# A change to a kernel

A Trainium2 kernel in raw Bass. Each change is traced through the code before it is run; then its result is given, and at the end why.

## The inputs

From the reference program:

~~~python
D_MODEL = 2048
BATCH = 1
SEQ = 256
DEPTH = 1
D_RNN = 2048
RNN_HEADS = 16
RNN_BLOCK = D_RNN // RNN_HEADS
CONV_WIDTH = 4
LRU_C = 8.0
MLA_HEADS = 16
Q_LORA = 512
KV_LORA = 512
QK_NOPE = 128
QK_ROPE = 64
V_HEAD = 128
ROPE_THETA = 10000.0
Q_BLOCK = 128
PEER_HEADS = 8
N_KEYS = 128
N_EXPERTS = N_KEYS * N_KEYS
D_KEY = 256
PEER_TOPK = 16
PEER_CHUNK = 128
DN_ALPHA = (2.0 * DEPTH) ** 0.25
DN_BETA = (8.0 * DEPTH) ** -0.25
LN_EPS = 1e-5
RMS_EPS = 1e-6
IN_WIDTHS = (D_RNN, D_RNN, Q_LORA, KV_LORA, QK_ROPE, D_MODEL, D_MODEL)
IN_COLS = sum(IN_WIDTHS)
IN_SPLITS = tuple(int(v) for v in np.cumsum(IN_WIDTHS)[:-1])
kernel_name = "hybrid_rglru_mla_peer_deepnorm_adaln"
~~~

The reference program's inputs, by name, type and shape:

~~~text
x: float32 [1, 256, 2048]
c: float32 [1, 2048]
positions: int32 [1, 256]
w_ada: float32 [1, 2048, 12288]
b_ada: float32 [1, 12288]
w_in: float32 [1, 2048, 9280]
conv_w: float32 [1, 4, 2048]
conv_b: float32 [1, 2048]
w_rg_a: float32 [1, 16, 128, 128]
b_rg_a: float32 [1, 2048]
w_rg_x: float32 [1, 16, 128, 128]
b_rg_x: float32 [1, 2048]
rg_lambda: float32 [1, 2048]
w_rnn_out: float32 [1, 2048, 2048]
q_norm_g: float32 [1, 512]
w_uq: float32 [1, 512, 3072]
kv_norm_g: float32 [1, 512]
w_ukv: float32 [1, 512, 4096]
w_mla_out: float32 [1, 2048, 2048]
w_o: float32 [1, 2048, 2048]
ln1_g: float32 [1, 2048]
ln1_b: float32 [1, 2048]
peer_wq: float32 [1, 2048, 2048]
peer_keys: float32 [1, 2, 128, 128]
peer_u: float32 [1, 16384, 2048]
peer_v: float32 [1, 16384, 2048]
ln2_g: float32 [1, 2048]
ln2_b: float32 [1, 2048]
~~~

## The kernel

This version passes the check below. Parts that the changes do not touch are left out, as marked.

~~~python
import math
from contextlib import ExitStack
import numpy as np
import concourse.bass as bass
from concourse import mybir
F32 = mybir.dt.float32
F32R = mybir.dt.float32r
U32 = mybir.dt.uint32
I32 = mybir.dt.int32
ALU = mybir.AluOpType
ACT = mybir.ActivationFunctionType
AX_X = mybir.AxisListType.X
P = 128
D = 2048
S = 256
NT = S // P
KT = D // P
HEADS = 16
RANK = 512
LT = RANK // P
NOPE, ROPE, VH = 128, 64, 128
CONV = 4
PH, NK, TOPK = 8, 128, 16
EXPERTS = PH * TOPK
ALPHA = 2.0 ** 0.25
LN_EPS, RMS_EPS = 1e-5, 1e-6
SM_SCALE = (NOPE + ROPE) ** -0.5
GELU_C, GELU_S = 0.044715, 2.0 * math.sqrt(2.0 / math.pi)
C_XR, C_GR, C_QC, C_KVC = 0, D, 2 * D, 2 * D + RANK
C_KR = C_KVC + RANK
C_GRNN = C_KR + ROPE
C_GMLA = C_GRNN + D
NORM_ROWS = ("ln1_g", "ln1_b", "ln2_b", "ln2_g")
UNIT = 2048
# ... lines 35 to 41 stand in the diff
K_ID, K_MASK, K_ROT, K_IOTA, K_INVF, K_ONES, K_END = 0, 128, 512, 640, 656, 657, 785
def constants():
    c = np.zeros((P, K_END), np.float32)
    c[:, K_ID:K_ID + P] = np.eye(P)
    tri = np.where(np.arange(P)[None, :] <= np.arange(P)[:, None], 0.0, -1e30)
    c[:, K_MASK:K_MASK + P] = tri
    c[:, K_MASK + 2 * P:K_MASK + 3 * P] = tri
    half = ROPE // 2
    for o in (0, ROPE):
        for m in range(half):
            c[o + m + half, K_ROT + o + m] = -1.0
            c[o + m, K_ROT + o + half + m] = 1.0
    c[:, K_IOTA:K_IOTA + TOPK] = np.arange(TOPK)
    freq = np.float32(10000.0) ** (-np.arange(0, ROPE, 2, dtype=np.float32) / np.float32(ROPE))
    c[:, K_INVF] = np.concatenate([freq] * 4)
    c[:, K_ONES:K_ONES + P] = 1.0
    return c
IN_COLS = [C_QC, C_KVC] + [c + 512 * g for g in range(4) for c in (C_XR, C_GR)]
IN_COLS += [C_GRNN + 512 * g for g in range(4)] + [C_GMLA + 512 * g for g in range(4)]
def unit_rows(w, cols, width=512):
    v = w.reshape(4, 4, P, w.shape[1])
    u = np.stack([v[:, :, :, c:c + width] for c in cols])
    return np.ascontiguousarray(u.transpose(0, 1, 3, 2, 4)).reshape(len(cols) * 4 * P, 4 * width)
def columns_of(*vectors):
    return np.ascontiguousarray(np.concatenate([np.reshape(v, (-1, P)) for v in vectors]).T)
def layouts(a):
    w_in, w_ada = a["w_in"][0], a["w_ada"][0]
    first = w_ada[:, :2 * D].reshape(2, RING, 2, P, 2, 4, 512).transpose(5, 0, 1, 3, 2, 4, 6)
    uq = a["w_uq"][0].reshape(LT, P, HEADS, NOPE + ROPE)
    ukv = a["w_ukv"][0].reshape(LT, P, HEADS, NOPE + VH)
    kr = w_in[:, C_KR:C_KR + ROPE].reshape(KT, P, ROPE).transpose(1, 0, 2)
# ... lines 73 to 79 stand in the diff
        "w_in_u": unit_rows(w_in, IN_COLS), "w_gr_u": unit_rows(w_in, (C_GR, C_GR + 256), 256),
        "w_kr": np.concatenate([kr, kr], axis=2).reshape(P, KT * 2 * ROPE),
        "w_uqr": uq[:, :, :, NOPE:].transpose(1, 0, 2, 3).reshape(P, LT * HEADS * ROPE),
        "w_uq_h": uq[:, :, :, :NOPE].transpose(2, 1, 0, 3).reshape(HEADS * P, LT * NOPE),
        "w_uk_h": ukv[:, :, :, :NOPE].transpose(2, 1, 0, 3).reshape(HEADS * P, LT * NOPE),
        "w_uv_p": ukv[:, :, :, NOPE:].reshape(LT, P, HEADS // 2, 2 * VH).transpose(2, 1, 0, 3).reshape(HEADS // 2 * P, LT * 2 * VH),
        "w_rg": gates.transpose(1, 0, 3, 2, 4).reshape(4 * 2 * P, 4 * P),
        "keysT": a["peer_keys"][0].transpose(2, 0, 1).reshape(P, 2 * NK),
    }
    for n in ("w_rnn_out", "w_mla_out", "w_o", "peer_wq"):
        out[n + "_u"] = unit_rows(a[n][0], wide)
    for n in ("ln1_g", "ln1_b", "ln2_g", "ln2_b", "peer_u", "peer_v"):
        out[n] = a[n]
    return {n: np.ascontiguousarray(v) for n, v in out.items()}
DOTS_STEPS, TOPK_STEPS = 12, 25
class Chain:
    def __init__(self, eng, sem):
        self.eng, self.sem, self.base, self.n = eng, sem, 0, 0
# ... lines 98 to 103 left out
    def enter(self, i, first, per):
        self.kept, self.per = self.base + self.n, per
        self.base, self.n = i * per + (self.kept - first * per), 0
# ... lines 107 to 109 left out
def build(nc, t, out):
    with ExitStack() as ctx:
        def sem(name):
            return ctx.enter_context(nc.semaphore(name))
        with nc.sbuf_tensor("front", [P, FRONT], F32) as front, nc.sbuf_tensor("arena", [P, ARENA], F32) as arena:
            pass
        split = {n: ctx.enter_context(nc.sbuf_tensor(f"split_{n}", [P, words], F32R)) for n, words in (
            ("ring", RING * UNIT), ("f0", 2 * D), ("between0", 2 * D), ("pada", 2 * D), ("ht", KT * S), ("w0", 4096), ("w1", 4096), ("between1", 2048),
            ("hg", KT * S), ("g0", KT * S), ("between2", KT * S), ("ot", KT * S))}
        ps = ctx.enter_context(nc.psum_tensor("ps", [P, 8, 512], F32))
        R_RING, R_MODS, R_PADA = 0, 8192, 16384
        R_HT, R_WORK, R_HG, R_G, R_OT, R_SM = 0, 4096, 14336, 18432, 26624, 30720
        def at(off, n):
            return arena[:, off:off + n]
# ... lines 124 to 132 left out
        ring = [infront(R_RING + UNIT * s, UNIT) for s in range(RING)]
        ring3 = [r.rearrange("p (t c) -> p t c", t=4) for r in ring]
        mods = [infront(R_MODS + D * i, D) for i in range(4)]
        pada = [infront(R_PADA + D * i, D) for i in range(2)]
        hT = at3(R_HT, KT, S)
        acc = at(R_G + KT * S, 2 * D).rearrange("p (j h c) -> p j h c", j=4, h=2)
        early_flat = [at(R_HG, D), at(R_HG + D, D), mods[0], pada[0], pada[1], mods[1]]
        early_w = [p.rearrange("p (t c) -> p t c", t=4) for p in early_flat]
# ... lines 141 to 143 left out
        ones = cst[:, K_ONES:K_ONES + P]
# ... lines 145 to 151 left out
        cact = at(small(16), 16)
# ... lines 153 to 172 left out
        W = R_WORK
        qcT, kvT = at3(W, LT, S), at3(W + 1024, LT, S)
        cosT, sinT, krT = (at(W + o, S) for o in (2048, 2304, 2560))
        qkn = [at(W + 2816 + 2 * S * i, 2 * S) for i in range(2)]
        uqr = at3(R_G, LT, HEADS * ROPE)
        o_qr, o_qrs = R_G + 4096, R_G + 6144
        vv = [at3(R_OT + S * h, NT, VH) for h in range(HEADS)]
        sc = at(W + 4352, 384)
        pT = at3(W + 4736, 3, P)
        sq2 = [at3(W + 5120, LT, S), at3(W + 6144, LT, S)]
        rs2 = [at(W + 7168, S), at(W + 7424, S)]
        pt = [at(W + 7680 + S * i, S) for i in range(5)]
        krraw = at(W + 8960, S)
        rt = at(W + 9600, S)
        uq_flat = [at(W + 5120 + 512 * b, LT * NOPE) for b in range(2)]
        uk_flat = [at(W + 6144 + 512 * b, LT * NOPE) for b in range(2)]
        uv_flat = at(W + 7168, LT * 2 * VH)
        uq = [w.rearrange("p (k c) -> p k c", k=LT) for w in uq_flat]
        uk = [w.rearrange("p (k c) -> p k c", k=LT) for w in uk_flat]
# ... lines 192 to 197 stand in the diff
        o_acc2 = R_MODS + 4096
        ada_raw2 = [at(W + 1024 * i, 1024) for i in range(4)]
        XR, GR = R_MODS + 4096, R_MODS + 5120
        XC, RR, II, TP = (R_PADA + 1024 * i for i in range(4))
        GT = W + 8192
        wg_flat = [at(R_G + 3072 + 512 * k, 512) for k in range(2)]
        wg = at(R_G + 3072, 1024).rearrange("p (g h c) -> p g h c", g=2, h=4)
        def quad(off, j):
            return infront(off + S * j, S)
        x1 = [at(W + D * i, D) for i in range(NT)]
        h2 = [at(W + 2 * D + D * i, D) for i in range(NT)]
        keysT = at3(W + 8448, 2, P)
        stage, cand, onehot = at(W + 9216, 2 * NK), at3(W + 9472, TOPK, TOPK), at3(W + 9728, 2 * TOPK, TOPK)
        tk = [R_SM + 2 + K_MASK]
        def tk_at(n):
# ... lines 213 to 218 left out
        wo_t = [at(R_OT + 1024 * b, 1024) for b in range(2)]
        S_HT, S_HG, S_OT, S_MIX = (
            (split[h][:, :], split[l][:, :], off) for h, l, off in (
                ("f0", "ht", R_HT), ("w1", "hg", R_HG), ("ht", "ot", R_OT), ("w1", "g0", R_G)))
# ... lines 223 to 229 left out
        whi = [split["pada"][:, UNIT * i:UNIT * (i + 1)] for i in range(2)]
        wlo = [split["ring"][:, UNIT * i:UNIT * (i + 1)] for i in range(RING)]
        reused = [pada[1], mods[0], at(R_G, D), at(R_G + D, D)]
        wslot = ring + [pada[0]] + reused + [at(R_G + 3 * D, D), mods[3]] + reused + [pada[0]]
# ... lines 234 to 237 left out
        ln2 = [at(R_G + 2 * D, D), at(R_OT, D)]
        ln_t = at(R_OT + D, D)
        norm_rows = arena[0:4, R_G + 2 * D:R_G + 3 * D]
        zeros = colA
        zeros4 = zeros.unsqueeze(1).to_broadcast([P, 4, P])
        qT = [at3(R_G + KT * S + 1024 * i, 4, S) for i in range(2)]
        uslot = [at(R_HG, D), at(R_HG + D, D), mods[1], mods[2]] + ring
        vslot = [at(R_G + 3 * D, D)] + reused + [pada[0], at(R_HT, D), at(R_HT + D, D)]
        first_u = (0, 1, 2, 3, 4, 5, 6, 7, 0, 1, 2, 3, 4, 5, 6, 7)
        diag = [at(W + 8192 + P * i, P) for i in range(8)]
        in_cst, in_par, in_pos, in_xT, in_kr = (sem(n) for n in ("in_cst", "in_par", "in_pos", "in_xT", "in_kr"))
        in_ring = [sem(f"in_ring{i}") for i in range(RING)]
        in_head = [sem(f"in_head{i}") for i in range(2)]
        in_wg, in_x2, in_ln1, in_rows, in_keys = (sem(n) for n in ("in_wg", "in_x2", "in_ln1", "in_rows", "in_keys"))
        rows_need, rows_ok, ln2_rows_ok = (sem(n) for n in ("rows_need", "rows_ok", "ln2_rows_ok"))
        in_ln_cols = sem("in_ln_cols")
        in_wq = {u: sem(f"in_wq{u}") for u in (4, 5, 6, 7, 8, 9, 10, 15)}
# ... lines 255 to 260 stand in the diff
        mod_used, col_ok = sem("mod_used"), sem("col_ok")
        in_u = [sem(f"in_u{i}") for i in range(8)]
        in_v = [sem(f"in_v{i}") for i in range(8)]
        dve_s, act_s, pool_s = sem("dve_self"), sem("act_self"), sem("pool_self")
        rope_ok = sem("rope_ok")
        pool_gate, dve_gate = sem("pool_gate"), sem("dve_gate")
        ada_used = sem("ada_used")
        sigc_ok, y_need, y_ok = (sem(n) for n in ("sigc_ok", "y_need", "y_ok"))
        r_ok, sin_ok = sem("angles_ok"), sem("sin_ok")
        acc_ok, modc_done, hT_ok = (sem(n) for n in ("acc_ok", "modc_done", "hT_ok"))
        unit_used, out_act, out_dve = (sem(n) for n in ("unit_used", "out_act", "out_dve"))
        kr_done, kr_out, krot_done, kr_ok = (sem(n) for n in ("kr_done", "kr_out", "krot_done", "kr_ok"))
        sq_ok, ssq_done, std_ok, lat_ok = (sem(n) for n in ("sq_ok", "ssq_done", "std_ok", "lat_ok"))
        in_uqr, q_done, q_out, q_rot, q_rotout = (sem(n) for n in ("in_uqr", "q_done", "q_out", "q_rot", "q_rotout"))
        h_qk, h_qkout, h_v, h_vout = (sem(f"h_{n}") for n in ("qk", "qkout", "v", "vout"))
        h_s, h_neg, h_exp, h_p, h_t, h_tout, h_o, h_oout = (sem(f"h_{n}") for n in ("s", "neg", "exp", "p", "t", "tout", "o", "oout"))
        xc_ok, gates_done, gates_out, tanh_ok, sqrt_ok, gelu_in, gelu_ok, hg_ok, in_gate_ok = (sem(n) for n in (
            "xc_ok", "gates_done", "gates_out", "tanh_ok", "sqrt_ok", "gelu_in", "gelu_ok", "hg_ok", "in_gate_ok"))
        mod_done, mod_ok, mix_ok, mix_t, mix_hi = (sem(n) for n in ("mod_done", "mod_ok", "mix_ok", "mix_t", "mix_hi"))
        var_ok, std1_ok, h2T_done, h2T_out = (sem(n) for n in ("var_ok", "std1_ok", "h2T_done", "h2T_out"))
        sc_done, sc_out, stage_ok, best_ok, gexp_ok, topk_ok, zero_ok = (sem(n) for n in (
            "sc_done", "sc_out", "stage_ok", "best_ok", "gexp_ok", "topk_ok", "zero_ok"))
        shift_ok, norm_ok, norm1_ok = sem("shift_ok"), sem("norm_ok"), sem("norm1_ok")
        decay_ok = sem("decay_ok")
        whi_ok, wlo_ok, shi_ok, slo_ok = (sem(n) for n in ("whi_ok", "wlo_ok", "shi_ok", "slo_ok"))
        dots_done, z_ok, a_ok, diag_ok, pv_done, y_done = (sem(n) for n in ("dots_done", "z_ok", "a_ok", "diag_ok", "pv_done", "y_done"))
        ln2_ok, in_out = sem("ln2_ok"), sem("in_out")
        ada_v = t["w_ada"][0].rearrange("(t p) c -> p t c", p=P)
        block = ctx.enter_context(nc.Block())
        def psblock(b):
            return ps[:, 2 * (b % 2):2 * (b % 2) + 2, :]
# ... lines 292 to 327 stand in the diff
                b = h % 2
                sp.dma_start(uq_flat[b], t["w_uq_h"][h * P:(h + 1) * P, :]).then_inc(in_head[b], 16)
                sp.dma_start(uk_flat[b], t["w_uk_h"][h * P:(h + 1) * P, :]).then_inc(in_head[b], 16)
            def value_weights(m):
                sp.dma_start(uv_flat, t["w_uv_p"][m * P:(m + 1) * P, :]).then_inc(in_uv, 16)
            def gate_weights(g):
                for k in range(2):
                    sp.dma_start(wg_flat[k], t["w_rg"][(2 * g + k) * P:(2 * g + k + 1) * P, :]).then_inc(in_wg, 16)
            def unit_load(b, s):
                sp.wait_ge(unit_used, 4 * b + s - 3)
                sp.dma_start(ring[s], input_unit(b, s)).then_inc(in_ring[s], 16)
            sp.wait_ge(lat_ok, 2)
            for h in range(2):
                head_weights(h)
            value_weights(0)
            for s in range(RING):
                unit_load(B_XR + 2, s)
# ... lines 345 to 347 left out
            for h in range(HEADS):
# ... lines 349 to 353 left out
                b = B_XR + 3 + h // 2
# ... lines 355 to 359 left out
            for b in range(B_XR + 3 + HEADS // 2, B_RNN):
                for s in range(RING):
                    unit_load(b, s)
            with sp.Fori(0, 4) as g:
                units("w_rnn_out_u", g, g + B_RNN)
            sp.dma_start(at(W + 8448, 2 * NK), t["keysT"]).then_inc(in_keys, 16)
            with sp.Fori(0, 2) as g:
                units("w_mla_out_u", g, g + B_MLA)
            sp.wait_ge(mod_used, 8 * KT)
            sp.dma_start(at3(W, NT, D), t["x"][0].rearrange("(t p) c -> p t c", p=P)).then_inc(in_x2, 16)
            sp.dma_start(ln_cols, t["ln1_c"]).then_inc(in_ln_cols, 16)
            with sp.Fori(2, 4) as g:
                units("w_mla_out_u", g, g + B_MLA)
            sp.wait_ge(unit_used, 4 * (B_RNN + 4))
            for i, n in enumerate(("ln1_g", "ln1_b")):
                sp.dma_start(ln1[i], bass.AP(t[n].tensor, t[n].offset, [[0, P], [1, D]])).then_inc(in_ln1, 16)
            with sp.Fori(0, 4) as g:
                units("w_o_u", g, g + B_O)
            def query_weights(u, landed):
# ... lines 379 to 385 stand in the diff
                query_weights(s, in_ring[s])
            for u in (4, 5, 7, 8):
                query_weights(u, in_wq[u])
            sp.wait_ge(out_dve, 14)
            query_weights(6, in_wq[6])
            sp.wait_ge(unit_used, 4 * B_WQ + 5)
            query_weights(15, in_wq[15])
            for s in range(RING):
                sp.wait_ge(unit_used, 4 * B_WQ + s + 6)
                query_weights(11 + s, in_wq[5 + s])
            sp.wait_ge(sc_done, 4)
            for i, n in enumerate(NORM_ROWS):
                sp.dma_start(norm_rows[i:i + 1, :], t[n]).then_inc(in_rows, 16)
            for T in range(NT):
# ... lines 400 to 404 left out
        def _(pool):
# ... lines 406 to 417 left out
            with pool.Fori(0, 4) as n:
# ... lines 419 to 432 left out
            def index_group(ix, H, e):
                pool.sem_inc(pool_gate, 1)
                me.do(pool.tensor_copy(ix[:, e % 8:e % 8 + GROUP], arena[:, bass.ds(H * TOPK + (o_idx + e), GROUP)].bitcast(U32)))
                me.wait()
                pool.sem_inc(pool_gate, 1)
# ... lines 438 to 467 left out
            with pool.Fori(1, last - 2) as H:
# ... lines 469 to 502 left out
        def _(pe):
            def mm(o, l, r, start, stop, **k):
                return pe.matmul(o, l, r, start=start, stop=stop, skip_group_check=True, **k)
            pe.wait_ge(in_cst, 16)
            def unit(b, s):
                o = psblock(b).rearrange("p b (h c) -> p (b h) c", h=2)
                pe.wait_ge(in_ring[s], 16 * (b + SLOT_BASE))
                w = ring[s][:, 0:1024].rearrange("p (t c) -> p t c", t=4)
                for k in range(4):
                    kt = 4 * s + k
                    for m in (2, 3):
                        last = mm(o[:, m, :], w[:, k, (m - 2) * P:(m - 1) * P], hT[:, kt, :], kt == 0 and m % 2 == 0, kt == KT - 1)
                last.then_inc(unit_used, 1)
            def early_half(j):
                pe.wait_ge(in_head[j % 2], 16 * (j // 2 + 1))
                for k in range(4):
                    kt = 4 * j + k
                    for m in range(2):
# ... lines 521 to 541 stand in the diff
                for c in range(3 if j < 3 else 2):
                    early_unit(j, c)
                pe.wait_ge(in_kr, 16)
                for kt in range(4 * j, 4 * j + 4):
                    last = mm(ps[:, 4, 0:S], krw[:, kt, :], hT[:, kt, :], False, kt == KT - 1)
                if j < 3:
                    ada_columns(j + 1)
                    early_half(j)
            last.then_inc(kr_done, 1)
            early_unit(3, 2)
            early_half(3)
            pe.wait_ge(kr_out, 1)
            mm(ps[:, 4, 0:S], cst[:, K_ROT:K_ROT + P], krraw, True, True).then_inc(krot_done, 1)
            for i in range(2):
                pe.wait_ge(sq_ok, i + 1)
                for k in range(LT):
                    last = mm(ps[:, 6 + i, 0:S], ones, sq2[i][:, k, :], k == 0, k == LT - 1)
                last.then_inc(ssq_done, 1)
            pe.wait_ge(out_act, B_XR)
            unit(B_XR + 1, 0)
# ... lines 562 to 564 left out
            for g in range(4):
                if g == 1:
                    pe.wait_ge(std_ok, 2)
                for a in range(2):
                    for k in range(LT):
                        last = mm(ps[:, 4 + g, a * S:(a + 1) * S], uqr[:, k, (2 * g + a) * P:(2 * g + a + 1) * P], qcT[:, k, :], k == 0, k == LT - 1)
                last.then_inc(q_done, 1)
            unit(B_XR + 1, 1)
            for g in range(4):
                pe.wait_ge(q_out, g + 1)
                mm(ps[:, 4 + g, :], cst[:, K_ROT:K_ROT + P], at(o_qr + 512 * g, 512), True, True).then_inc(q_rot, 1)
            unit(B_XR + 1, 2)
            unit(B_XR + 1, 3)
            pe.wait_ge(q_rotout, 4)
            pe.wait_ge(lat_ok, 2)
            def queries(h):
                b = h % 2
                pe.wait_ge(in_head[b], 32 * (h // 2 + 2))
                if h and h % 4 == 0:
                    pe.wait_ge(col_ok, h // 4)
                for k in range(LT):
                    mm(ps[:, 4, 0:S], uq[b][:, k, 0:NOPE], qcT[:, k, :], k == 0, k == LT - 1)
                for k in range(LT):
                    last = mm(ps[:, 4, S:2 * S], uk[b][:, k, :], kvT[:, k, :], k == 0, k == LT - 1)
# ... lines 589 to 596 left out
                for k in range(LT):
                    last = mm(ps[:, 7, 0:2 * VH], kvT[:, k, T * P:(T + 1) * P], uv[:, k, :], k == 0, k == LT - 1)
# ... lines 599 to 606 left out
            def scores_of(h):
# ... lines 608 to 613 left out
                half = slice(h % 2 * ROPE, (h % 2 + 1) * ROPE)
                qro = at(o_qr + S * (h // 2), S)
                for T in range(NT):
                    o = ps[:, 5, T * P:(2 * T + 1) * P]
                    n = (T + 1) * P
                    mm(o, qn[:, T * P:(T + 1) * P], kn[:, 0:n], True, False)
                    last = mm(o, qro[half, T * P:(T + 1) * P], krT[half, 0:n], False, True)
                last.then_inc(h_s, 1)
            def values(h):
                pe.wait_ge(h_tout, h + 1)
                pe.wait_ge(h_vout, min(h + 2, HEADS))
                mm(ps[:, 7, S:S + P], vv[h][:, 0, :], pT[:, 0, :], True, True)
                mm(ps[:, 7, S + P:2 * S], vv[h][:, 0, :], pT[:, 1, :], True, False)
                mm(ps[:, 7, S + P:2 * S], vv[h][:, 1, :], pT[:, 2, :], False, True).then_inc(h_o, 1)
            def gate(g, k):
                if k == 0:
                    pe.wait_ge(in_wg, 32 * (g + 1))
                    pe.wait_ge(xc_ok, g + 1)
                    pe.wait_ge(out_act, 2 * g + B_XR + 2)
                else:
                    pe.wait_ge(gates_out, 2 * g + 1)
                for m in range(4):
                    last = mm(ps[:, 2 + m // 2, (m % 2) * S:(m % 2 + 1) * S], wg[:, k, m, :], quad(XC, m), True, True)
                last.then_inc(gates_done, 1)
            def mod_columns(src, part):
                for k in range(8):
                    last = mm(ps[:, 4, 8 * part + k:8 * part + k + 1], src[:, k * P:(k + 1) * P], ones[:, 0:1], True, True)
                last.then_inc(modc_done, 1)
            def head_unit(b, s):
# ... lines 643 to 649 left out
                for k in range(4):
                    kt = 4 * s + k
                    for m in range(0 if b >= B_G else 4):
                        cols = slice(m * P, (m + 1) * P)
                        mm(o[:, m, :], wh[k // 2][:, k % 2, cols], hi[:, kt, :], kt == 0 and m % 2 == 0, False)
                        mm(o[:, m, :], wh[k // 2][:, k % 2, cols], lo[:, kt, :], False, False)
                        last = mm(o[:, m, :], wl[:, k, cols], hi[:, kt, :], False, kt == KT - 1)
                    for T in range(NT if b >= B_G else 0):
                        rows, ot = slice(T * P, (T + 1) * P), psblock(b)[:, T, :]
                        mm(ot, hi[:, kt, rows], wh[k // 2][:, k % 2, :], kt == 0, False)
                        mm(ot, hi[:, kt, rows], wl[:, k, :], False, False)
                        last = mm(ot, lo[:, kt, rows], wh[k // 2][:, k % 2, :], False, kt == KT - 1)
                last.then_inc(unit_used, 1)
            for h in range(HEADS):
                g, n = h // 4, h % 4
                b, s = B_XR + 2 + h // 2, 2 * (h % 2)
# ... lines 666 to 689 left out
            def split_blocks(b0, src, evac, ready, first=0, rounds=2, between=None, behind=None):
                hi, lo = by_tile(src[0]), by_tile(src[1])
                with pe.Fori(first, rounds) as g:
                    for k2 in range(2):
# ... lines 694 to 697 left out
                        for s in range(RING):
# ... lines 699 to 702 left out
                            for k in range(4):
                                kt = 4 * s + k
                                start, end = kt == 0, kt == KT - 1
                                for T in range(NT):
                                    rows = slice(T * P, (T + 1) * P)
                                    mm(o[:, T, :], hi[:, kt, rows], wh[:, k, :], start, False)
                                    mm(o[:, T, :], hi[:, kt, rows], wl[:, k, :], False, False)
                                    last = mm(o[:, T, :], lo[:, kt, rows], wh[:, k, :], False, end)
# ... lines 711 to 713 left out
            def modulation(ch):
# ... lines 715 to 717 left out
                for kt in range(KT):
                    last = mm(ps[:, 4 + kt // 4, kt % 4 * P:(kt % 4 + 1) * P],
# ... lines 720 to 725 left out
            def branch_blocks(first, rounds, between=None):
                split_blocks(B_G2, S_HT, lambda g, k: pe.wait_ge(out_act, g * 2 + (B_G2 + k - 1)),
                             first=first, rounds=rounds, between=between, ready=lambda s: pe.wait_ge(slo_ok, s + 1))
            def attended_blocks(first, rounds, behind):
                split_blocks(B_MLA, S_OT, lambda g, k: pe.wait_ge(out_dve, g * 2 + (5 + k)),
                             first=first, rounds=rounds, ready=lambda s: pe.wait_ge(slo_ok, 12), behind=behind)
            def output_blocks(first, rounds, behind=None):
                split_blocks(B_O, S_MIX, lambda g, k: pe.wait_ge(out_dve, g * 2 + (9 + k)),
                             first=first, rounds=rounds, ready=lambda s: pe.wait_ge(slo_ok, 12 + s + 1), behind=behind)
# ... lines 735 to 780 left out
            def query_unit(u, half=(0, 1, 2, 3), depth=(0, 1, 2, 3)):
                b, s = B_WQ + u // RING, u % RING
# ... lines 783 to 787 left out
                else:
                    pe.wait_ge(in_ring[s], 16 * (B_WQ + SLOT_BASE))
                for k in depth:
                    kt = 4 * s + k
                    for m in half:
                        last = mm(o[:, m, :], wslot3[u][:, k, m * P:(m + 1) * P], hT[:, kt, :], kt == 0 and m % 2 == 0, kt == KT - 1)
                return last
            def query_half(s, T):
                pe.wait_ge(h2T_out if T == 0 else h2T1_out, s + 1)
                for k in range(4):
                    kt = 4 * s + k
                    for m in range(2):
                        last = mm(ps[:, 0, m * S + T * P:m * S + (T + 1) * P], wslot3[s][:, k, m * P:(m + 1) * P], hT[:, kt, T * P:(T + 1) * P],
                                  kt == 0 and m == 0, kt == KT - 1)
                return last
            def scores(b):
# ... lines 804 to 808 left out
                for T in range(NT):
                    for q in range(4):
                        last = mm(ps[:, 4 + 2 * k + T, q * P:(q + 1) * P], qT[k][:, q, T * P:(T + 1) * P], keysT[:, q % 2, :], True, True)
# ... lines 812 to 815 left out
            for s in range(RING):
                pe.wait_ge(*((in_ring[s], 16 * (B_WQ + SLOT_BASE))))
# ... lines 818 to 822 left out
            for q in range(2):
                last = mm(ps[:, 2, q * P:(q + 1) * P], qT[0][:, q, 0:P], keysT[:, q, :], True, True)
# ... lines 825 to 827 left out
            for s in range(RING):
# ... lines 829 to 831 left out
            for s in range(1, RING):
                query_unit(s, (2, 3)).then_inc(unit_used, 1)
            for b in range(1, 4):
                pe.wait_ge(*((stage_ok, 1) if b == 1 else (out_act, B_RNN + b)))
                for s in range(RING):
                    query_unit(RING * b + s).then_inc(unit_used, 1)
# ... lines 838 to 840 left out
            pe.sem_inc(pv_done, 2 * GROUP)
            def products(H, T, count=TOPK, end=False):
                for e in range(count):
# ... lines 844 to 846 left out
                    for j in range(4):
                        last = mm(ps[:, 4 * T + j, :], diag[q], vslot[q][:, j * 512:(j + 1) * 512], False, end and e == TOPK - 1)
                    last.then_inc(pv_done, 1)
            def last_products(H, T, count):
                pe.wait_ge(diag_ok, H * TOPK + TOPK)
                for e in range(TOPK - count, TOPK):
                    pe.wait_ge(in_v[e % 8], H * 32 + 32)
                for j in range(4):
                    for e in range(TOPK - count, TOPK):
                        last = mm(ps[:, 4 * T + j, :], diag[e % 8], vslot[e % 8][:, j * 512:(j + 1) * 512], False, e == TOPK - 1)
                    last.then_inc(y_done, 1)
            def row_broadcast(n):
                pe.wait_ge(in_rows, 64)
                pe.wait_ge(*((ln2_rows_ok, 1) if n == 3 else (rows_need, n + 1)))
                for j in range(4):
                    last = mm(ps[:, j, :], ident[0:4, n:n + 1].to_broadcast([4, P]), norm_rows[:, j * 512:(j + 1) * 512], True, True)
                last.then_inc(rows_ok, 1)
            pe.wait_ge(zero_ok, 1)
            for T in range(NT):
                pe.wait_ge(*((out_act, B_RNN + 5) if T == 0 else (mod_ok, 4)))
                for j in range(4):
                    mm(ps[:, 4 * T + j, :], zeros, zeros4, True, False)
# ... lines 869 to 876 left out
                with pe.Fori(1 if T == 0 else PH + 4, (T + 1) * PH - 1) as H:
                    products(H, T)
                if T == 0:
                    products(PH - 1, T, end=True)
                    pe.wait_ge(pv_done, 2 * GROUP + EXPERTS)
                    pe.sem_inc(y_done, 4)
                else:
                    products(NT * PH - 1, T, count=TOPK - 2)
                    last_products(NT * PH - 1, T, 2)
        @block.scalar
        def _(act):
# ... lines 888 to 902 left out
            latent(B_QC, W, 6)
            latent(B_KVC, W + 1024, 2)
# ... lines 905 to 909 left out
            channels_out(B_XR, infront(XR, 1024))
            act.wait_ge(halves_used, 4)
# ... lines 912 to 920 left out
            def head_weight(i):
                b, s = B_SPLIT + i // RING, i % RING
                act.wait_ge(in_ring[s], 16 * (b + SLOT_BASE))
                if i == 0:
                    act.wait_ge(q_done, 4)
                else:
                    act.wait_ge(unit_used, 4 * b + s - 1 if i > 1 else 4 * B_XR + 5)
# ... lines 928 to 932 left out
                A(wh[0], ring[s][:, 0:1024], ACT.Copy)
                A(wh[1], ring[s][:, 1024:2048], ACT.Copy).then_inc(whi_ok, 1)
            head_weight(0)
            head_weight(1)
            act.wait_ge(unit_used, 4 * (B_XR + 2))
            A(infront(GR + 512, 512), ps[:, 3, :], ACT.Copy).then_inc(out_act, 1)
            def output(h):
                act.wait_ge(h_o, h + 1)
                A(at(R_OT + S * h, S), ps[:, 7, S:2 * S], ACT.Copy).then_inc(h_oout, 1)
            def probabilities(h):
# ... lines 943 to 945 left out
                A(at(W + 4736, 3 * P), ps[:, 6, 0:3 * P], ACT.Copy).then_inc(h_tout, 1)
            def gate_out(g, k):
# ... lines 948 to 951 left out
                act.sem_inc(gates_out, 1)
# ... lines 953 to 971 left out
            for h in range(HEADS):
                g, n = h // 4, h % 4
                b = B_XR + 2 + h // 2
# ... lines 975 to 981 left out
                A(at3(R_OT + S * (h - h % 2), 2, S)[:, :, h % 2 * VH:(h % 2 + 1) * VH], ps[:, 7, 0:2 * VH].rearrange("p (a c) -> p a c", a=2), ACT.Copy).then_inc(h_vout, 1)
# ... lines 983 to 1005 left out
            def weight(g, b, s):
                act.wait_ge(in_ring[s], g * 32 + 16 * (b + SLOT_BASE))
                act.wait_ge(unit_used, g * 8 + (4 * b + s - 1))
                A(whi[s % 2], ring[s], ACT.Copy).then_inc(whi_ok, 1)
            def weights(b0, evac=None, first=0, rounds=2, behind=None):
                with act.Fori(first, rounds) as g:
# ... lines 1012 to 1055 left out
            weights(B_MLA, first=1, rounds=2, behind=behind_second)
            weights(B_O, rounds=1, behind=behind_output)
            for u in (2, 3, 4, 5, 6, 7):
                weight(0, B_O + 2 + u // RING, u % RING)
# ... lines 1060 to 1072 left out
            def stage_scores(H, ahead):
                A(stage, arena[:, bass.ds(H * (2 * NK) + (R_OT + ahead * 2 * NK), 2 * NK)], ACT.Copy).then_inc(stage_ok, 1)
# ... lines 1075 to 1083 left out
            def scores_out(b):
                act.wait_ge(sc_done, b + 1)
                for T in range(NT):
                    A(at(R_OT + D * T + 512 * b, 512), ps[:, 4 + 2 * (b % 2) + T, :], ACT.Copy).then_inc(sc_out, 1)
# ... lines 1088 to 1101 left out
            act.sem_inc(sc_out, 4)
# ... lines 1103 to 1116 left out
            act.sem_inc(a_ok, 2)
# ... lines 1118 to 1145 left out
            def loop(first, end):
                with act.Fori(first, end) as H:
                    me.enter(H, first, TOPK // GROUP)
# ... lines 1149 to 1156 left out
                me.leave(end - first)
# ... lines 1158 to 1194 left out
        def _(dve):
# ... lines 1196 to 1204 left out
            me.do(TT(cact, colB[:, 0:16], sigc, ALU.mult))
            me.wait()
            def softplus():
                me.do(TS(lt[3], lam_c, -1.0, None, ALU.mult))
                me.wait()
                me.do(TT(lt[0], lt[3], lam_c, ALU.max))
                me.wait()
                dve.sem_inc(y_need, 1)
                dve.wait_ge(y_ok, 1)
                me.do(TS(lt[2], lt[1], 2.0, None, ALU.add))
                me.wait()
                me.do(V.reciprocal(lt[2], lt[2]))
                me.wait()
                me.do(TT(lt[1], lt[1], lt[2], ALU.mult))
                me.wait()
                me.do(TT(lt[2], lt[1], lt[1], ALU.mult))
                me.wait()
                me.do(TS(lt[4], lt[2], 1.0 / 19.0, None, ALU.mult))
                me.wait()
                for k in range(17, 2, -2):
                    me.do(STT(lt[4], lt[4], 1.0 / k, lt[2], ALU.add, ALU.mult))
                    me.wait()
                me.do(STT(lt[4], lt[4], 1.0, lt[1], ALU.add, ALU.mult))
                me.do(TS(lt[3], lt[3], 0.0, 4.0, ALU.max, ALU.mult))
                me.wait()
                me.do(STT(sp4, lt[4], 8.0, lt[3], ALU.mult, ALU.add))
                me.wait()
                me.do(TS(sigc, sp4, -2.0, None, ALU.mult))
                me.wait()
            def angles():
# ... lines 1235 to 1243 left out
                me.wait()
                c1 = 6.28125
                c2 = float(np.float32(np.round((2.0 * math.pi - c1) * 2.0 ** 21) / 2.0 ** 21))
                c3 = 2.0 * math.pi - c1 - c2
                src = pt[1]
                for c in (c1, c2, c3):
                    me.do(STT(pt[2], pt[3], -c, src, ALU.mult, ALU.add))
                    me.wait()
                    src = pt[2]
                me.do(TS(pt[2], pt[2], 3.1415925, -3.1415925, ALU.min, ALU.max))
                me.wait()
                dve.sem_inc(r_ok, 1)
            def sines():
                dve.wait_ge(sin_ok, 2)
                me.do(V.tensor_copy(sinT, pt[3]))
# ... lines 1259 to 1288 stand in the diff
                    sines()
            for i, lat in enumerate((qcT, kvT)):
                dve.wait_ge(out_act, i + 1)
                TT(sq2[i], lat, lat, ALU.mult).then_inc(sq_ok, 1)
            dve.wait_ge(krot_done, 1)
            me.wait()
            me.do(TT(rt, krraw, cosT, ALU.mult))
            me.do(TT(krT, ps[:, 4, 0:S], sinT, ALU.mult))
            me.wait()
            TT(krT, krT, rt, ALU.add).then_inc(kr_ok, 1)
            for i, lat in enumerate((qcT, kvT)):
                dve.wait_ge(std_ok, i + 1)
                me.do(V.reciprocal(rs2[i], rs2[i]))
                me.wait()
                for k in range(LT):
# ... lines 1304 to 1330 left out
            dve.sem_inc(rope_ok, 1)
            def convolve(g):
                dve.wait_ge(out_act, 2 * g + B_XR + 1)
# ... lines 1334 to 1343 left out
                dve.sem_inc(xc_ok, 1)
            gt = at(GT, 1024)
            ii, tp, xc = (infront(o, 1024) for o in (II, TP, XC))
            def gelu_argument(g):
                dve.wait_ge(out_act, 2 * g + B_XR + 2)
# ... lines 1349 to 1364 left out
            def scan(g):
# ... lines 1366 to 1368 left out
                me.wait()
                for m in range(4):
                    me.do(V.tensor_tensor_scan(quad(XC, m), at(R_HG + 1024 * g + S * m, S), quad(II, m), 0.0, ALU.mult, ALU.add))
                me.wait()
                me.do(TT(qq, xc, gt, ALU.mult))
                me.wait()
                dve.sem_inc(hg_ok, 1)
            def modulate(g, first, last):
                for kt in range(first, last):
                    i = KT * g + kt
                    dve.wait_ge(in_ada[i % 3], 16 * (i // 3 + 1))
                    if kt:
                        dve.wait_ge(mod_used, i)
                        STT(ada_acc, ada_raw[i % 3], cact[:, kt:kt + 1], ada_acc, ALU.mult, ALU.add).then_inc(mod_used, 1)
# ... lines 1383 to 1389 stand in the diff
                o, w = (0, 4096) if j is None else (1024 * j, 1024)
                dve.wait_ge(shi_ok, n)
                TT(src[1][:, o:o + w], at(src[2] + o, w), src[0][:, o:o + w].bitcast(F32), ALU.subtract).then_inc(slo_ok, 4 if j is None else 1)
            def low_channels(j):
                dve.wait_ge(unit_used, 4 * (B_XR + 1) + j + 1)
                low(S_HT, 1, j)
            def head_weight(i):
                s, wh = i % RING, head_high(i)
                dve.wait_ge(whi_ok, i + 1)
                for j in range(2):
                    part = slice(1024 * j, 1024 * (j + 1))
                    last = TT(wlo[s][:, part], ring[s][:, part], wh[j].bitcast(F32), ALU.subtract)
                last.then_inc(wlo_ok, 1)
            def weight(g, b, s):
                dve.wait_ge(whi_ok, g * 8 + (4 * (b - B_SPLIT) + s + 1))
                TT(wlo[s], ring[s], whi[s % 2].bitcast(F32), ALU.subtract).then_inc(wlo_ok, 1)
            def first_weight(s):
                dve.wait_ge(in_ring[s], 16 * (B_G2 + SLOT_BASE))
                V.tensor_copy(whi[s], ring[s]).then_inc(whi_ok, 1)
# ... lines 1409 to 1477 left out
            def weights(b0, evac, more=None, rounds=2, extra=None):
                with dve.Fori(0, rounds) as g:
# ... lines 1480 to 1482 left out
            def chunk_rows(g, i):
                part = front[:, bass.ds(g * 1024 + o_acc2, 1024)]
                for kt in (2 * i, 2 * i + 1):
                    dve.wait_ge(in_ada2[kt % 4], g * 64 + 16 * (kt // 4 + 1))
                    if kt:
                        dve.wait_ge(mod_used, g * KT + (4 * KT + kt))
                        STT(part, ada_raw2[kt % 4], cact[:, kt:kt + 1], part, ALU.mult, ALU.add).then_inc(mod_used, 1)
                    else:
                        TS(part, ada_raw2[0], cact[:, 0:1], None, ALU.mult).then_inc(mod_used, 1)
            last_part = infront(o_acc2 + 3 * 1024, 1024)
            def last_rows(g, i):
                dve.wait_ge(in_ada2[i % 4], g * 32 + (3 * 64 + 16 * (i // 4 + 1)))
                dve.wait_ge(mod_used, g * 8 + (7 * KT + i))
                STT(last_part, ada_raw2[i % 4], cact[:, bass.ds(g * 8 + i, 1)], last_part, ALU.mult, ALU.add).then_inc(mod_used, 1)
            evac_steps = {B_G2: 0, B_RNN: 1, B_MLA: 2, B_O: 6}
            dve.sem_inc(out_dve, 2)
# ... lines 1499 to 1506 left out
            def gated(j, g, b):
# ... lines 1508 to 1511 left out
                dve.sem_inc(out_dve, 1)
            def mixed(g, b):
# ... lines 1514 to 1516 left out
                dve.sem_inc(mix_ok, 1)
# ... lines 1518 to 1530 left out
            def gated_out(g, b):
# ... lines 1532 to 1537 left out
                dve.sem_inc(out_dve, 1)
            def residual(g, b):
                k = b % 2
                for T in range(NT):
                    xs = arena[:, bass.ds(g * 1024 + (W + D * T + 512 * k), 512)]
                    me.do(STT(xs, xs, ALPHA, wo_t[k][:, T * 512:(T + 1) * 512], ALU.mult, ALU.add))
                me.wait()
                for T in range(NT):
                    me.do(V.bn_stats(arena[:, bass.ds(g * 12 + (o_bn[T] + 6 * k), 6)], arena[:, bass.ds(g * 1024 + (W + D * T + 512 * k), 512)]))
# ... lines 1547 to 1593 left out
            dve.sem_inc(out_dve, 1)
# ... lines 1595 to 1614 left out
            def hold():
                me.wait()
                dve.sem_inc(dve_gate, 1)
# ... lines 1618 to 1632 left out
            def top_halves(H):
                dve.wait_ge(stage_ok, H + 1)
                dve.sem_inc(dve_gate, 1)
# ... lines 1636 to 1676 left out
            dve.sem_inc(dots_done, 2 * GROUP)
# ... lines 1678 to 1687 left out
            for e in range(TOPK):
# ... lines 1689 to 1691 left out
                dve.wait_ge(in_u[s], 16 * (first_u[:e + 1].count(s)))
# ... lines 1693 to 1728 left out
            def sums_read():
# ... lines 1730 to 1733 left out
                dve.sem_inc(rows_need, 1)
            def norm_row(n, op):
# ... lines 1736 to 1739 left out
                dve.sem_inc(rows_need, 1)
# ... lines 1741 to 1748 left out
            def loop(first, end, T):
                with dve.Fori(first, end) as H:
                    me.enter(H, first, DOTS_STEPS + TOPK_STEPS)
                    dots(H, T, True)
                me.leave(end - first)
# ... lines 1754 to 1785 left out
~~~

## The check

Each version is built for the chip and then run in the instruction-level simulator with its race detector on. The run must end, and the outputs must be finite and agree with the reference within bounds. A version can fail by a data race, a semaphore race, a deadlock, NaN or inf, wrong values, a read of memory that it has not written, or a refusal by the build. The simulator fills memory that was never written with NaN and refuses most reads of bytes that still belong to an earlier tile. The race detector takes semaphore waits and drains, with what follows from them, as order. Queue order serves between TensorE's matmuls and transposes, except in the row-tile case below; on another engine it does not order a compute instruction's write after an earlier compute instruction's read, whatever the distance. It also counts as data races, when nothing orders them, two engines on one PSUM bank and 32-partition quadrant, reads included; two matmuls from different row tiles of one tiling mode into one bank and quadrant; and two Pool instructions in which different Q7 cores both read or both write the same 16 partitions, the cores being counted from each operand's start partition. A wait on an engine's compute instruction covers its earlier compute instructions. Most reads of SBUF or PSUM bytes last written under another tensor's name are refused, padding included.

## Change 1, to the kernel above

~~~diff
--- before.py
+++ after.py
@@ -35,7 +35,9 @@
 RING = 4
 B_QC, B_KVC, B_XR, B_G, B_G2, B_RNN, B_MLA, B_O, B_WQ, B_END = 0, 1, 2, 10, 12, 18, 22, 26, 30, 34
 ADA_UNITS = 2 * KT
-SLOT_BASE = ADA_UNITS // RING - B_XR
+PE_ADA = (1, 4, 7, 10, 13, 15)
+DVE_ADA = tuple(kt for kt in range(KT) if kt not in PE_ADA)
+SLOT_BASE = ADA_UNITS // RING - B_XR - 1
 B_SPLIT = B_XR + 2
 GROUP = 4
 FRONT, ARENA = 20480, 32520
@@ -73,7 +75,7 @@
     gates = np.stack([a[n][0].reshape(4, 4, P, P) for n in ("w_rg_a", "w_rg_x")])
     wide = range(0, D, 512)
     out = {
-        "x": a["x"], "xT": a["x"][0].T.reshape(KT, P, S).transpose(1, 0, 2).reshape(P, KT * S),
+        "x": a["x"], "xT": a["x"][0].T.reshape(4, 4, P, S).transpose(0, 2, 1, 3).reshape(4 * P, 4 * S),
         "par": columns_of(a["conv_w"], a["conv_b"], a["b_rg_a"], a["b_rg_x"], a["rg_lambda"], a["c"], a["q_norm_g"], a["kv_norm_g"], a["b_ada"]),
         "ln1_c": columns_of(a["ln1_g"], a["ln1_b"]), "positions": a["positions"], "w_ada": a["w_ada"],
         "ada_first": first.reshape(ADA_UNITS * P, UNIT),
@@ -192,6 +194,7 @@
         uv = uv_flat.rearrange("p (k c) -> p k c", k=LT)
         krw = at3(R_OT, KT, 2 * ROPE)
         half_flat = [infront(R_MODS + 3 * D + 1024 * i, 1024) for i in range(2)]
+        first_ada = ring + early_flat[3:] + [at(W + 5120, UNIT)]
         half_w = [w.rearrange("p (t c) -> p t c", t=4) for w in half_flat]
         ada_acc = at(W + 9216, 1024)
         ada_raw = [at(o, 1024) for o in (R_G + 6144, R_G + 7168, R_G + 2048)]
@@ -255,6 +258,8 @@
         half_done, score0_done, half_ok, h2T1_out = (sem(n) for n in ("half_done", "score0_done", "half_ok", "h2T1_out"))
         in_early = [sem(f"in_early{i}") for i in range(6)]
         in_uv = sem("in_uv")
+        in_ada7 = sem("in_ada7")
+        first_in = in_ring + in_early[3:] + [in_ada7]
         halves_used = sem("halves_used")
         in_ada = [sem(f"in_ada{i}") for i in range(3)]
         in_ada2 = [sem(f"in_ada2_{i}") for i in range(4)]
@@ -292,36 +297,45 @@
         @block.sync
         def _(sp):
             sp.dma_start(at(o_par, P + 24 + 6 * KT), t["par"]).then_inc(in_par, 16)
-            def ada(j, i, first):
+            def ada(j, i):
                 for s in range(RING):
-                    if not first:
-                        sp.wait_ge(ada_used, i * 8 + (16 * j + 2 * (s - 3)))
+                    sp.wait_ge(ada_used, i * 8 + (16 * j + 2 * (s - 3) - len(PE_ADA)))
                     sp.dma_start(ring[s], t["ada_first"][bass.ds(i * (RING * P) + (8 * j + s) * P, P), :]).then_inc(in_ring[s], 16)
+            def x_chunk(j):
+                sp.dma_start(at(R_HT + 1024 * j, 1024), t["xT"][j * P:(j + 1) * P, :]).then_inc(in_xT, 16)
+            def first_half(j):
+                if j >= 2:
+                    sp.wait_ge(halves_used, j - 1)
+                sp.dma_start(half_flat[j % 2], half_unit(0, j)).then_inc(in_head[j % 2], 16)
             def input_unit(b, s):
                 return t["w_in_u"][(4 * b + s) * P:(4 * b + s + 1) * P, :]
             def half_unit(h, s):
                 return t["w_gr_u"][(4 * h + s) * P:(4 * h + s + 1) * P, :]
+            for u in range(2 * RING):
+                sp.dma_start(first_ada[u], t["ada_first"][u * P:(u + 1) * P, :]).then_inc(first_in[u], 16)
+                if u == 5:
+                    x_chunk(0)
             for j in range(4):
-                if j == 0:
-                    ada(0, 0, True)
-                    sp.dma_start(at(R_HT, KT * S), t["xT"]).then_inc(in_xT, 16)
-                with sp.Fori(1 if j == 0 else 0, 2) as i:
-                    ada(j, i, False)
+                if j == 1:
+                    sp.wait_ge(modc_done, len(PE_ADA))
+                if j:
+                    x_chunk(j)
+                    with sp.Fori(0, 2) as i:
+                        ada(j, i)
+                    if j == 1:
+                        sp.dma_start(at(R_OT, KT * 2 * ROPE), t["w_kr"]).then_inc(in_kr, 16)
+                    first_half(j - 1)
                 for c, b in enumerate((B_QC, B_KVC, B_XR)):
                     if j >= 2:
                         sp.wait_ge(unit_used, 3 * j - 5 + c)
                     sp.dma_start(early_flat[3 * (j % 2) + c], input_unit(b, j)).then_inc(in_early[3 * (j % 2) + c], 16)
-                if j >= 2:
-                    sp.wait_ge(halves_used, j - 1)
-                sp.dma_start(half_flat[j % 2], half_unit(0, j)).then_inc(in_head[j % 2], 16)
-                if j == 0:
-                    sp.dma_start(at(R_OT, KT * 2 * ROPE), t["w_kr"]).then_inc(in_kr, 16)
+            first_half(3)
             def units(w, g, b):
                 for s in range(RING):
                     sp.wait_ge(unit_used, b * RING + (s - 3))
                     sp.dma_start(ring[s], t[w][bass.ds(g * (RING * P) + s * P, P), :]).then_inc(in_ring[s], 16)
             sp.dma_start(at(R_G, LT * HEADS * ROPE), t["w_uqr"]).then_inc(in_uqr, 16)
-            sp.wait_ge(ada_used, 2 * ADA_UNITS)
+            sp.wait_ge(ada_used, 2 * ADA_UNITS - len(PE_ADA))
             for s in range(RING):
                 sp.dma_start(ring[s][:, 0:1024], half_unit(1, s)).then_inc(in_ring[s], 16)
             def head_weights(h):
@@ -379,7 +393,7 @@
                 sp.dma_start(wslot[u], t["peer_wq_u"][u * P:(u + 1) * P, :]).then_inc(landed, 16)
             sp.wait_ge(slo_ok, 16)
             query_weights(9, in_wq[9])
-            sp.wait_ge(modc_done, 12)
+            sp.wait_ge(modc_done, len(PE_ADA) + 12)
             query_weights(10, in_wq[10])
             for s in range(RING):
                 sp.wait_ge(unit_used, 4 * B_WQ + s - 3)
@@ -521,21 +535,32 @@
                         last = mm(ps[:, 5, m * S:(m + 1) * S], half_w[j % 2][:, k, m * P:(m + 1) * P], hT[:, kt, :], kt == 0 and m == 0, kt == KT - 1)
                 last.then_inc(halves_used, 1)
             def ada_columns(j):
-                pe.wait_ge(acc_ok, j + 1)
+                pe.wait_ge(acc_ok, j + 2)
                 for h in range(2):
                     for k in range(4):
                         o = S + 8 * j + 4 * h + k
-                        last = mm(ps[:, 4, o:o + 1], acc[:, j, h, k * P:(k + 1) * P], ones[:, 0:1], j == 0 and h == 0 and k == 0, True)
+                        last = mm(ps[:, 4, o:o + 1], acc[:, j, h, k * P:(k + 1) * P], ones[:, 0:1], False, True)
+                last.then_inc(modc_done, 1)
+            def first_columns(kt):
+                pe.wait_ge(first_in[kt // 2], 16)
+                w = first_ada[kt // 2][:, kt % 2 * 1024:(kt % 2 + 1) * 1024].rearrange("p (h c) -> p h c", h=2)
+                for h in range(2):
+                    for k in range(4):
+                        o = S + 4 * h + k
+                        last = mm(ps[:, 4, o:o + 1], w[:, h, k * P:(k + 1) * P], cact[:, kt:kt + 1], kt == PE_ADA[0] and h == 0 and k == 0, False)
                 last.then_inc(modc_done, 1)
             def early_unit(j, c):
                 o = ps[:, (6, 2, 0)[c]:(6, 2, 0)[c] + 2, :].rearrange("p b (h c) -> p (b h) c", h=2)
                 i = 3 * (j % 2) + c
-                pe.wait_ge(in_early[i], 16 * (j // 2 + 1))
+                pe.wait_ge(in_early[i], 16 * (j // 2 + 1 + j % 2))
                 for k in range(4):
                     kt = 4 * j + k
                     for m in range(4):
                         last = mm(o[:, m, :], early_w[i][:, k, m * P:(m + 1) * P], hT[:, kt, :], kt == 0 and m % 2 == 0, kt == KT - 1)
                 last.then_inc(unit_used, 1)
+            pe.wait_ge(acc_ok, 1)
+            for kt in PE_ADA:
+                first_columns(kt)
             ada_columns(0)
             for j in range(4):
                 pe.wait_ge(hT_ok, 4 * j + 4)
@@ -1259,30 +1284,33 @@
                 me.do(TT(pt[4], pt[4], pt[4], ALU.mult))
                 me.wait()
                 me.do(TS(cosT, pt[4], -2.0, 1.0, ALU.mult, ALU.add))
+            dve.sem_inc(acc_ok, 1)
+            softplus()
             for j in range(4):
                 part = at(R_G + KT * S + 1024 * j, 1024)
-                for kt in range(KT):
+                mine = KT * j - len(PE_ADA) if j else 0
+                for n, kt in enumerate(range(KT) if j else DVE_ADA):
                     i, s = kt // 8, kt // 2 % RING
-                    if kt % 2 == 0:
-                        dve.wait_ge(in_ring[s], j * 32 + 16 * (i + 1))
-                    raw = ring[s][:, kt % 2 * 1024:(kt % 2 + 1) * 1024]
+                    if j:
+                        dve.wait_ge(in_ring[s], j * 32 + 16 * i)
+                    else:
+                        dve.wait_ge(first_in[kt // 2], 16)
+                    raw = (ring[s] if j else first_ada[kt // 2])[:, kt % 2 * 1024:(kt % 2 + 1) * 1024]
                     if kt:
-                        dve.wait_ge(ada_used, j * KT + kt)
+                        dve.wait_ge(ada_used, mine + n)
                         STT(part, raw, cact[:, kt:kt + 1], part, ALU.mult, ALU.add).then_inc(ada_used, 1)
                     else:
                         TS(part, raw, cact[:, 0:1], None, ALU.mult).then_inc(ada_used, 1)
-                dve.wait_ge(ada_used, j * KT + KT)
+                dve.wait_ge(ada_used, KT * (j + 1) - len(PE_ADA))
                 dve.sem_inc(acc_ok, 1)
-                dve.wait_ge(modc_done, j + 1)
-                dve.wait_ge(in_xT, 16)
+                dve.wait_ge(modc_done, len(PE_ADA) + j + 1)
+                dve.wait_ge(in_xT, 16 * (j + 1))
                 me.do(TT(sh1, ps[:, 4, S + 8 * j:S + 8 * j + 4], modc[:, 4 * j:4 * j + 4], ALU.add))
                 me.do(TT(sc1, ps[:, 4, S + 8 * j + 4:S + 8 * j + 8], modc[:, KT + 4 * j:KT + 4 * j + 4], ALU.add))
                 me.wait()
                 for k in range(4):
                     h = at(R_HT + 1024 * j + S * k, S)
                     TS(h, h, sc1[:, k:k + 1], sh1[:, k:k + 1], ALU.mult, ALU.add).then_inc(hT_ok, 1)
-                if j == 0:
-                    softplus()
                 if j == 1:
                     angles()
                 if j == 2:
@@ -1383,7 +1411,7 @@
                     else:
                         TS(ada_acc, ada_raw[i % 3], cact[:, 0:1], None, ALU.mult).then_inc(mod_used, 1)
             def columns(n, count):
-                dve.wait_ge(modc_done, 4 + n + count)
+                dve.wait_ge(modc_done, len(PE_ADA) + 4 + n + count)
                 c = modc[:, 2 * KT + 8 * n:2 * KT + 8 * (n + count)]
                 TT(c, c, ps[:, 4, 0:8 * count], ALU.add).then_inc(col_ok, 1)
             def low(src, n, j=None):
~~~

### Trace

1. The diff in order.
- Constants: PE_ADA has 6 tiles, DVE_ADA 10; SLOT_BASE goes from 6 to 5.
- `xT` becomes 4 row blocks of [P, 1024].
- `first_ada` has eight slots (ring, `early_flat[3:]`, `W+5120`); `in_ada7` and `first_in` are new.
- sync: eight ungated first loads, four `x_chunk` loads on `in_xT`, reordered `ada`, halves and `w_kr`, and a new `modc_done` wait.
- A later `modc_done` wait rises by 6.
- PE: `first_columns` writes bank 4; the `acc_ok` and `in_early` counts change.
- DVE: an early `acc_ok` increment, `softplus` moved, new `ada_used`, `in_ring` and `in_xT` counts, `columns` raised by 6.

2. Ring counts. Each slot takes one load among the first eight units, then two for each of j=1,2,3: seven in all. Half unit 1 is the eighth load, 128. `unit(B_XR+1, s)` waits 16*(3+5)=128. DVE at j=1 waits 32*1+16*0=32 (second load), then 48; j=2 gives 64, 80; j=3 gives 96, 112. All match.

3. Ring reuse. DVE adds 10 for j=0, then 16 per part, total 58 = 64-6. For j=1, i=0, s=0 the wait is 16-6-6=4; slot 0 needs DVE tile 0 only, count 1. Slots 1, 2, 3 wait 6, 8, 10 against 3, 4, 5 needed. PE reads tiles 1, 4, 7 there, closed by `sp.wait_ge(modc_done, len(PE_ADA))`. For j=1, i=1, s=0 the wait is 12 = 10+2; s=3 waits 18 = tile 7. For j=2, i=0, s=0 it is 20 = after tile 9 of j=1. The last, j=3, i=1, s=3, is 8+48-6=50 = 42+8. Exact.

4. Other first slots. Units 4, 5, 6 lie in pada[0], pada[1], mods[1]; those are overwritten by the early loads at j=1, after `ada(1,1)` reached 18, past DVE's 10, and after PE's six increments. The `in_early` waits for j=1 and j=3 are 32 and 48, the second and third loads; j=0 and j=2 wait 16 and 32. Unit 7 covers W+5120 to W+7168, which is `sq2`; DVE writes `sq2` after its own reads and after `modc_done` 7, which covers PE's tile 15. No overlap with `pt` at W+7680.

5. PE arithmetic. `first_columns` computes weight.T @ cact[:, kt], into columns S to S+7. The first matmul, kt=1, has start True and clears bank 4's bits; later columns overwrite then add, as the Trainium skill's PSUM page states for `has_written`. `ada_columns(0)` adds DVE's sum of the other ten tiles, start False. The kr group in columns 0 to S-1 also starts False and its bits are clear. `cact` is ready: `me.wait()` stands after its write, and DVE's `acc_ok` increment comes later. Operands are fp32 SBUF, output PSUM, legal.

6. Bank 4 sharing. DVE reads it after `modc_done` 6+j+1. PE's next bank-4 writes stand behind `pe.wait_ge(hT_ok, 4 * j + 4)`, issued by DVE after those reads were waited on. No collision.

7. Deadlock question. `w_kr` and half 0 now follow `ada(1,1)`, which needs `ada_used` 18. DVE reaches that once j=0 finishes, needing `modc_done` 7 and `in_xT` 16, with no need of kr. DVE j=1 then needs `modc_done` 8, from `ada_columns(1)`, after early units of j=0 and kr; both are loaded by then. `ada(2,1)` needs 34, DVE j=2 tile 7, which needs only `modc_done` 8. `ada(3,1)` needs 50, hence `modc_done` 9, from PE at the end of j=1 after half 0. Half 1 and the j=2 units come after j=2's `ada`, in time. No cycle in the printed lines.

8. Moved `softplus`. It now precedes the parts; its `y_need`/`y_ok` exchange remains ahead of `r_ok`. It overwrites `sigc`, whose old contents are read only for `cact`, whose write was waited on. The `lt` offsets are in omitted lines.

9. x layout. Reshape (4,4,P,S) and transpose (0,2,1,3) give row j*P+p, column k*S+s, which is hT tile 4j+k. Values match.

10. `in_xT`. Before, one DMA and a wait of 16 for each j. Now four DMAs raise the same semaphore, and DVE does `dve.wait_ge(in_xT, 16 * (j + 1))`. Is chunk 0 complete before chunk 1 is issued? Chunk 1 stands only behind `modc_done` 6. Those six increments come from `first_columns`, which waits on `first_in` and `acc_ok`, never on `in_xT` or `hT_ok`. DVE's wait for 16 comes after `modc_done` 7, so chunk 1 can be in flight with chunk 0 and before that wait.

11. Does the queue close it? The Trainium skill's DMA page says a DMA increments through up to 16 engines finishing independently, completion is not FIFO per issuing engine, and two DMAs in flight on one semaphore can satisfy a wait early. Value 16 can thus be made of parts of chunks 0 and 1. DVE would then modulate tiles whose data has not all landed.

12. Later chunks. Chunk 2 is issued after `ada_used` 18, which proves DVE passed the wait for 16 but not the wait for 32; that one comes after `ada_used` 26. Chunk 1 can still be open. Chunk 3 is issued after `ada_used` 34, while the wait for 48 follows 42. The same gap repeats. Only the wait for 64 takes every increment.

13. Weighing. Ring counts, slots, bank 4 and layout hold. The fault is the shared `in_xT` with partial waits: different increments can meet the wait for 16, and no printed line orders them. Missing order on the hT bytes follows from the same fault, but the semaphore ambiguity arises first. Forecast: a semaphore race on `in_xT`.

Verdict before the run: it fails with a semaphore race (chance of passing: 10 in 100).

### Result

The version passed the check. It also gave the right result on a Trainium2 chip.

## Why change 1 passed

A near version failed with a semaphore race:

~~~text
SemaphoreRace: PE (I-1717) waits for semaphore $105 in_ring0 >= 16, which can be met by SP (I-53) (incremented it to 16) and also by SP (I-57) (incremented it to 32): on hardware the wait may pass after either.
~~~

From that version to this one:

~~~diff
--- before.py
+++ after.py
@@ -38,5 +38,5 @@
 PE_ADA = (1, 4, 7, 10, 13, 15)
 DVE_ADA = tuple(kt for kt in range(KT) if kt not in PE_ADA)
-SLOT_BASE = ADA_UNITS // RING - B_XR
+SLOT_BASE = ADA_UNITS // RING - B_XR - 1
 B_SPLIT = B_XR + 2
 GROUP = 4
@@ -259,4 +259,6 @@
         in_early = [sem(f"in_early{i}") for i in range(6)]
         in_uv = sem("in_uv")
+        in_ada7 = sem("in_ada7")
+        first_in = in_ring + in_early[3:] + [in_ada7]
         halves_used = sem("halves_used")
         in_ada = [sem(f"in_ada{i}") for i in range(3)]
@@ -311,5 +313,5 @@
                 return t["w_gr_u"][(4 * h + s) * P:(4 * h + s + 1) * P, :]
             for u in range(2 * RING):
-                sp.dma_start(first_ada[u], t["ada_first"][u * P:(u + 1) * P, :]).then_inc(in_ring[u % RING], 16)
+                sp.dma_start(first_ada[u], t["ada_first"][u * P:(u + 1) * P, :]).then_inc(first_in[u], 16)
                 if u == 5:
                     x_chunk(0)
@@ -541,5 +543,5 @@
                 last.then_inc(modc_done, 1)
             def first_columns(kt):
-                pe.wait_ge(in_ring[kt // 2 % RING], 16 * (kt // 8 + 1))
+                pe.wait_ge(first_in[kt // 2], 16)
                 w = first_ada[kt // 2][:, kt % 2 * 1024:(kt % 2 + 1) * 1024].rearrange("p (h c) -> p h c", h=2)
                 for h in range(2):
@@ -551,5 +553,5 @@
                 o = ps[:, (6, 2, 0)[c]:(6, 2, 0)[c] + 2, :].rearrange("p b (h c) -> p (b h) c", h=2)
                 i = 3 * (j % 2) + c
-                pe.wait_ge(in_early[i], 16 * (j // 2 + 1))
+                pe.wait_ge(in_early[i], 16 * (j // 2 + 1 + j % 2))
                 for k in range(4):
                     kt = 4 * j + k
@@ -1290,5 +1292,8 @@
                 for n, kt in enumerate(range(KT) if j else DVE_ADA):
                     i, s = kt // 8, kt // 2 % RING
-                    dve.wait_ge(in_ring[s], j * 32 + 16 * (i + 1))
+                    if j:
+                        dve.wait_ge(in_ring[s], j * 32 + 16 * i)
+                    else:
+                        dve.wait_ge(first_in[kt // 2], 16)
                     raw = (ring[s] if j else first_ada[kt // 2])[:, kt % 2 * 1024:(kt % 2 + 1) * 1024]
                     if kt:
~~~

The near version issued all eight first loads ungated, and two shared each `in_ring` semaphore. PE's `in_ring0 >= 16` could be met by I-53 or I-57, likely `u` = 0 and `u` = 4. Nothing ordered the increment by I-57 after PE's wait or after the increments by I-53. Now `.then_inc(first_in[u], 16)` gives each first load its own semaphore within that burst, and PE and DVE wait on `first_in[kt // 2]`. The later counts follow: `SLOT_BASE` falls by one, DVE uses `j * 32 + 16 * i`, and `early_unit` adds `j % 2`.

The closest remaining place is `in_xT`, shared by four chunks. Chunk 0 is issued before `u` = 6 and 7. Chunk 1 waits for `modc_done` 6, whose last increment follows PE's wait on `first_in[7]`. DVE waits on it too, for tile 14, before `in_xT` 16. These DMAs span 128 partitions, so they use 16 engines. The Trainium skill's DMA page says a semaphore write lands only after every earlier write from that SDMA engine, across queues. A full 16 on `first_in[7]` therefore implies chunk 0's data and increments. Chunks 2 and 3 are likewise issued after DVE consumed ring loads issued behind the preceding chunk. The deciding rule is the skill page's; that the checker credits the same order is likely, inferred from the pass.

The trace in hindsight. Step 10 went wrong. It stated that chunk 1 "can be in flight with chunk 0" because `first_columns` waits "never on `in_xT` or `hT_ok`". It did not ask which DMAs behind chunk 0 those waits cover: `PE_ADA` ends in 15, so PE waits on `first_in[7]`, issued after `x_chunk(0)`.

Step 11 cited the warning that completion is not FIFO, but its example is a later k = 1 DMA. The strongly ordered increment, with all 16 engines in the later DMA, was not applied.

Step 12's "Chunk 1 can still be open" is false. `ada_used` 18 is DVE's tile 7 of j=1, after its wait on ring slot 3's load, which was issued behind chunk 1. `ada_used` 34 does the same for chunk 2. DVE has also waited on later ring loads before its `in_xT` waits for 32, 48 and 64. Step 13's "no printed line orders them" is false for the same reason: the printed `first_in` and `in_ring` waits order each chunk before the next is issued. Steps 2 and 4 counted the `in_ring` and `in_early` waits correctly, but did not say why the eight ungated loads need separate semaphores.

To carry over. When several DMAs share a semaphore with partial waits, check whether each next DMA is issued after the wait that must not count it, or after a gate that observed the full count of the preceding DMA, or of one issued behind it on the same queue, both running on 16 engines. Loads issued in one ungated burst have no such gate between them.
